# A change to a kernel

A Trainium2 kernel in raw Bass. Each change is traced through the code before it is run; then its result is given, and at the end why.

## The inputs

From the reference program:

~~~python
D_MODEL = 1024
BATCH = 1
SEQ = 256
DEPTH = 2
CHUNK = 64
Q_BLOCK = 128
MLA_HEADS = 8
MLA_NOPE = 64
MLA_ROPE = 32
MLA_V = 64
Q_LORA = 384
KV_LORA = 256
ROPE_THETA = 10000.0
SB_HEADS = 8
SB_DIM = 64
C_HEADS = 16
C_DIM = 64
LEFT_CHUNKS = 8
BAND = (LEFT_CHUNKS + 1) * CHUNK
REL_CLIP = 256
D_FF = -(-8 * D_MODEL // (3 * 256)) * 256
EVEN_IN = Q_LORA + KV_LORA + MLA_ROPE + 3 * SB_HEADS * SB_DIM
MIX_EVEN = MLA_HEADS * MLA_V + SB_HEADS * SB_DIM
MIX_ODD = C_HEADS * C_DIM
N_EVEN = (DEPTH + 1) // 2
N_ODD = DEPTH // 2
RMS_EPS = 1e-6
N_META = 16
HEAD_DIM = 64
A_Q_HEADS = D_MODEL // HEAD_DIM
A_KV_HEADS = A_Q_HEADS // 4
IDX_HEADS = 8
IDX_DIM = 64
B_HEADS = D_MODEL // HEAD_DIM
D_FF_2 = 4 * D_MODEL
BLOCK = 128
TOPK_MAX = 256
EPS = 1e-6
N_A = DEPTH // 2
N_B = DEPTH - N_A
A_Q_W = A_Q_HEADS * HEAD_DIM
A_KV_W = A_KV_HEADS * HEAD_DIM
IDX_Q_W = IDX_HEADS * IDX_DIM
A_IN_W = A_SPLITS[-1] + IDX_HEADS
B_W = B_HEADS * HEAD_DIM
KV_IN_W = 2 * B_W + B_HEADS
def setup_inputs(seed=0):
    out = dict(first_inputs(seed))
    for name, value in second_inputs(seed + 1).items():
        if name != "x":
            out[name + "_2"] = value
    return out
def setup_inputs(seed=0):
    import zlib
    import numpy as np
    out = dict(_drawn_inputs(seed))
    spreads = {}
    factors = {'ev_g_cq': 3.222,
     'ev_g_ckv': 2.731,
     'a_q_gain_2': 8.0,
     'a_k_gain_2': 8.0,
     'kv_norm_2': 8.0,
     'kv_k_gain_2': 8.0,
     'b_q_gain_2': 8.0}
    for name, (base, spread) in spreads.items():
        noise = np.random.default_rng([zlib.crc32(name.encode()), seed]).standard_normal(out[name].shape)
        drawn = base * np.exp(spread * noise) if base else spread * noise
        out[name] = __import__('jax').numpy.asarray(drawn.astype(out[name].dtype))
    for name, factor in factors.items():
        out[name] = (out[name] * factor).astype(out[name].dtype)
    return out
~~~

## The kernel

This version passes the check below. Parts that the changes do not touch are left out, as marked.

~~~python
import math
from contextlib import ExitStack
import concourse.bass as bass
import numpy as np
from concourse import mybir
ALU = mybir.AluOpType
ACT = mybir.ActivationFunctionType
AX = mybir.AxisListType
F32 = mybir.dt.float32
F32R = mybir.dt.float32r
BF16 = mybir.dt.bfloat16
P = 128
D = 1024
DC = D // P
META = 16
SEQ = 256
T = META + SEQ
# ... lines 18 to 21 left out
HD = 64
FF1 = 2816
FC1 = FF1 // P
FF2 = 4096
FC2 = FF2 // P
TOPK = 64
EPS = 1e-6
NEG = -1e30
# ... lines 30 to 33 left out
PHASES = [
# ... lines 35 to 41 stand in the diff
START = {}
# ... lines 43 to 47 left out
BSTART = {}
_n = 0
for _name, _k in PHASES:
    BSTART[_name] = _n
# ... lines 52 to 57 left out
_n = BSTART["mix"]
# ... lines 59 to 65 stand in the diff
GCOL.update(cq=80, ckv=83, aq=85, ak=86, kk=87, bq=88, fb=89, aqt=90)
# ... lines 67 to 73 stand in the diff
    CCOL[_name] = (_n, _n + _k)
# ... lines 75 to 94 left out
        self.sem, self.done, self.it, self.per, self.here = sem, 0, None, 0, 0
    def enter(self, it, per):
        self.it, self.per, self.here = it, per, 0
# ... lines 98 to 100 left out
        self.it, self.per, self.here = None, 0, 0
    def next(self):
        if self.it is None:
            self.done += 1
            return self.done
        self.here += 1
        return At(self.done + self.here, self.it, self.per).value()
def program(nc, stream, xT, metaT, gains, consts, relh, decay, out):
    with ExitStack() as ctx:
        def sb(name, cols, dt=F32):
            return ctx.enter_context(nc.sbuf_tensor(name, [P, cols], dt))
        def sem(name):
            return ctx.enter_context(nc.semaphore(name))
        def sems(names):
            return [sem(name) for name in names.split()]
# ... lines 116 to 126 left out
        c_t = sb("constants", NCONST)
# ... lines 128 to 140 stand in the diff
        def area(at, cols):
            assert at + cols <= SCR, (at, cols)
            return scr[:, at:at + cols]
        Q0, K0, V0 = 0, DC * T, 2 * DC * T
        q_all = area(Q0, DC * T).rearrange("p (c t) -> p c t", t=T)
        k_all = area(K0, DC * T).rearrange("p (c t) -> p c t", t=T)
# ... lines 147 to 149 left out
        x2_t = area(V0 + T, 3 * T).rearrange("p (b t) -> p b t", b=3)
# ... lines 151 to 154 left out
        small = sb("softmax_columns", 64)[:, :]
        yb = area(S0, 4 * T).rearrange("p (b t) -> p b t", b=4)
        y2 = area(S0 + 4 * T, 2 * T).rearrange("p (b t) -> p b t", b=2)
        ysq = area(S0 + 6 * T, 2 * T).rearrange("p (b t) -> p b t", b=2)
        E0 = S0 + 8 * T
# ... lines 160 to 164 left out
        relu_t = area(E0 + 664, 2 * T).rearrange("p (b t) -> p b t", b=2)
        mc = area(E0 + 664 + 2 * T, 2 * T).rearrange("p (b t) -> p b t", b=2)
# ... lines 167 to 173 stand in the diff
            area(K0 + 2 * T * i, 2 * T).rearrange("p (b t) -> p b t", b=2) for i in range(4))
# ... lines 175 to 185 left out
        def const(name):
            a, b = CCOL[name]
            return c_t[:, a:b]
# ... lines 189 to 200 left out
        bank = [ctx.enter_context(nc.psum_tensor(f"bank{i}", [P, 512], F32)) for i in range(8)]
# ... lines 202 to 204 left out
        consts_cast, bias_set, stored = sems("consts_cast bias_set stored")
        w_loaded = sems("w_loaded0 w_loaded1 w_loaded2 w_loaded3")
        w_hi, w_lo, w_used, evac = sems("w_hi w_lo w_used evacuated")
# ... lines 208 to 216 left out
        y_sq, y_stat, y_rstd, y_norm, y_cos, y_sin, y_turned, y_done = sems(
# ... lines 218 to 225 left out
        rel_loaded = sems("rel_loaded0 rel_loaded1")
        lat_hi, lat_lo, lat_sq, lat_stat, lat_rstd, kr_rot, kr_done = sems(
            "lat_hi lat_lo lat_sq lat_stat lat_rstd kr_rot kr_done")
# ... lines 229 to 240 stand in the diff
            return cols.stop - cols.start
# ... lines 242 to 252 left out
        def unit_mm(pe, n, dst, xhi, xlo, cols, chunks=DC, at=0, first=True, last=True, x=None, used=True, inside=None):
# ... lines 254 to 367 left out
        def x2_dve(dve, m):
            dve.scalar_tensor_tensor(out=h[:, m, FIRST], in0=h[:, m, FIRST], scalar=gain("final", m), in1=rstd[:, 1, FIRST],
                                     op0=ALU.mult, op1=ALU.mult).then_inc(x2_done, 1)
# ... lines 371 to 385 left out
        def resid_act(act, link, name, kc, cols, norm, gname, ahead=0):
# ... lines 387 to 493 left out
        def sqrelu_pool(pool, name, cols, i0, k0):
            with pool.Fori(0, FC2 // 4) as it:
                b0 = At(BSTART[name], it, 4)
                for j in range(4):
# ... lines 498 to 503 left out
# ... lines 504 to 511 stand in the diff
# ... lines 512 to 569 left out
        def proj_act(act, link, name, kind, cols, between=None, end=True):
            n_cols = width(cols)
            def body(g, k, it, trips):
                def rms(j):
                    act.wait_ge(y_stat, (g + (RFIRST[name] + j + 1)).value())
                    if (g + (OFIRST[name] + j - 1)).c > 0:
                        act.wait_ge(y_done, (g + (OFIRST[name] + j - 1)).value())
                    if (g + (RFIRST[name] + j)).c > 0:
                        act.wait_ge(y_rstd, (g + (RFIRST[name] + j)).value())
                    act.activation(lg[:, cols], bank[5 + j % 2][:, 0:n_cols], ACT.Ln, scale=1.0 / HD, bias=bias[:, 0:1]).then_inc(link.sem, 1)
                    act.wait_ge(link.sem, link.next())
                    act.activation(hr[:, j % 2, cols], lg[:, cols], ACT.Exp, scale=-0.5).then_inc(y_rstd, 1)
# ... lines 582 to 626 left out
        def proj_dve(dve, link, name, kind, cols, first=None, scale=1.0, gcol=None, norm=0, between=None):
# ... lines 628 to 663 left out
        class Heads:
            def __init__(self, name, head0, pairs, pre, q, k, v, va, add, chunk0, cols, obank=0, more=(), sbanks=((4, 5),)):
                self.sbanks = sbanks
                self.name, self.head0, self.pairs, self.pre = name, head0, pairs, pre
                self.q, self.k, self.v, self.va, self.add = q, k, v, va, add
                self.chunk0, self.cols, self.pt, self.obank = chunk0, cols, probT, bank[obank]
                self.bufs = [prob[:, 0, :], prob[:, 1, :]] + list(more)
                self.n = len(self.bufs)
                self.nmx, self.ssum, self.rinv = (
                    small[:, 24 + 12 * k:36 + 12 * k].rearrange("p (b n) -> p b n", b=6) for k in range(3))
                self.w0, self.w1 = pre + 128, pre + 256
# ... lines 675 to 715 left out
        def half(ap, i):
            return ap[64 * (i % 2):64 * (i % 2) + 64]
        def v_of(i, tile, rows=P):
            c = V0 + (i // 2) * 384 + tile * 128 + 64 * (i % 2)
            return scr[0:rows, c:c + 64]
        mla = Heads("mla", 0, 4, 0, lambda i: mq[0:96, i, :], lambda i: mk[0:96, i, :],
                    lambda i, t: scr[:, L0 + (4 + i // 2) * 256 + t * 128 + 64 * (i % 2):][:, 0:64], None,
# ... lines 723 to 735 stand in the diff
# ... lines 736 to 743 left out
        def pair_scores_pe(pe, a, s):
# ... lines 745 to 748 left out
            for i in pair:
                pe.matmul(sc[i % 2][:, 0:a.w0], a.q(i)[:, 0:128], a.k(i)[:, 0:a.w0], start=True, stop=True,
                          skip_group_check=True)
# ... lines 752 to 1022 left out
            def rms(j):
                cols = fox_cols(j)
                act.wait_ge(y_stat, r0 + j + 1)
                if j >= 2:
                    act.wait_ge(y_done, j - 1)
                act.wait_ge(y_rstd, r0 + j)
                act.activation(lg[:, cols], bank[2 + (b0 + fox_at(j)) % 2][:, 0:width(cols)], ACT.Ln, scale=1.0 / HD,
                               bias=bias[:, 0:1]).then_inc(link.sem, 1)
                act.wait_ge(link.sem, link.next())
                act.activation(hr[:, j % 2, cols], lg[:, cols], ACT.Exp, scale=-0.5).then_inc(y_rstd, 1)
# ... lines 1033 to 1174 left out
        def mix_pe(pe):
# ... lines 1176 to 1236 left out
            for j in range(4, DC):
                pe.wait_ge(evac, BSTART["out0"] + max(j - 3, 3 if j == 5 else 0))
                unit_mm(pe, At(START["out0"] + j), bank[OUT_BANKS["out0"][j]][:, 0:SEQ], ahi, alo, FIRST)
# ... lines 1240 to 1246 stand in the diff
                if m == 4:
# ... lines 1248 to 1341 left out
            dve.tensor_copy(rowsb[:, :], const("rep")).then_inc(consts_cast, 1)
            dve.wait_ge(kr_rot, 1)
            dve.tensor_tensor(kro[64:96, FIRST], bank[7][64:96, 0:SEQ], const("sinm")[64:96, :], ALU.mult).then_inc(link.sem, 1)
            dve.wait_ge(link.sem, link.next())
            dve.tensor_tensor(lyb[64:96, 1, FIRST], lyb[64:96, 0, FIRST], const("cosm")[64:96, :], ALU.mult).then_inc(link.sem, 1)
# ... lines 1347 to 1370 left out
                    dve.tensor_tensor(mq[64:96, 2 * p + i, :], swapped_q[64:96, i, :], const("sinm")[64:96, :],
                                      ALU.mult).then_inc(m_sin, 1)
# ... lines 1373 to 1409 left out
                    pool.tensor_tensor(turned[64:96, i, :], mq[64:96, 2 * p + i, :], const("cosm")[64:96, :], ALU.mult).then_inc(m_cos, 1)
# ... lines 1411 to 1470 left out
            dve.tensor_tensor(x, x, const("before").rearrange("p (c n) -> p c n", n=P), ALU.mult).then_inc(z_masked, 1)
# ... lines 1472 to 1479 left out
                dve.tensor_tensor(x, x, const("before").rearrange("p (c n) -> p c n", n=P), ALU.mult).then_inc(z_w, 1)
        def stick_out_dve(dve, s):
# ... lines 1482 to 1493 stand in the diff
        def rope_of(i):
            name, j = DSA[i]
            return ROPED[name] + j if name in ROPED else None
        SWAPS = 4 * 16
        def swapped(eng, o):
            eng.wait_ge(y_swapped[o % 4], SWAPS * (o // 4 + 1))
        def dsa_swap_sp(sp, i):
            name, j = DSA[i]
            o = rope_of(i)
            if name == "dk":
                sp.wait_ge(y_norm, rms_of(i) + 1)
                y = y2[:, rms_of(i) % 2, :]
            else:
                sp.wait_ge(evac, BSTART["ki"] + i + 1)
# ... lines 1508 to 1515 stand in the diff
            def unit(i):
                pe.wait_ge(evac, b0 + i - 3)
                if i >= 4:
                    name, j = DSA[i - 4]
                    if name in RFIRST:
# ... lines 1521 to 1529 stand in the diff
                    norm_pe(pe, BETWEEN, WHOLE)
            def first(i):
                name, j = DSA[i]
                if name == "dk":
                    pe.wait_ge(y_sq, rms_of(i) + 1)
                    pe.matmul(dsa_bank(i)[:, 0:T], const("headones"), ysq[:, rms_of(i) % 2, :], start=True, stop=True).then_inc(y_stat, 1)
# ... lines 1536 to 1548 stand in the diff
                    y, out_v = dsa_slot(i), dsa_bank(i)
                    pe.transpose(out_v[0:META, 256:384], y[:, ta:ta + META], const("ident"))
                    pe.transpose(out_v[:, 0:128], y[:, t0:t0 + 128], const("ident"))
# ... lines 1552 to 1570 stand in the diff
                    pe.matmul(bank[4 + i][:, 0:128], q[i][:, 0:128], k[i][:, 0:128], start=True, stop=True, skip_group_check=True)
                for i in range(2):
                    pe.matmul(bank[4 + i][:, 128:384], q[i][:, 128:256], k[i][:, 0:256], start=True, stop=True, skip_group_check=True)
                for i in range(2):
                    pe.matmul(bank[6 + i][0:META, 0:T], q[i][:, 256:T], k[i][:, 0:T], start=True, stop=True).then_inc(ix_ready, 1)
            a = dsa
# ... lines 1577 to 1601 stand in the diff
# ... lines 1602 to 1630 left out
        def dsa_act(act, link):
            n0, b0 = START["ki"], BSTART["ki"]
            def square(i):
# ... lines 1634 to 1637 left out
                act.activation(ysq[:, r % 2, :], dsa_slot(i), ACT.Square).then_inc(y_sq, 1)
            def rms(i):
                r = rms_of(i)
# ... lines 1641 to 1653 stand in the diff
                if r > 0:
                    act.wait_ge(y_rstd, r)
# ... lines 1656 to 1664 left out
            def index(p):
                for i in (2 * p, 2 * p + 1):
                    act.wait_ge(ix_ready, i + 1)
                    if i == 0:
                        act.wait_ge(ix_clear, 2)
                    if i > 1:
                        act.wait_ge(ix_acc, 2 * i - 1)
                    act.activation(relu_t[64:P, i % 2, 0:128], bank[4 + i % 2][64:P, 0:128], ACT.Relu).then_inc(ix_relu, 1)
                    act.activation(relu[:, i % 2, 128:384], bank[4 + i % 2][:, 128:384], ACT.Relu).then_inc(ix_relu, 1)
                    act.activation(relu_t[0:META, i % 2, :], bank[6 + i % 2][0:META, 0:T], ACT.Relu).then_inc(ix_relu, 1)
            def query(i):
                name, j = DSA[i]
                r = rope_of(i)
# ... lines 1678 to 1715 stand in the diff
# ... lines 1716 to 1729 left out
        def dsa_dve(dve, link):
            n0, b0 = START["ki"], BSTART["ki"]
            def unit(i):
# ... lines 1733 to 1767 stand in the diff
                dve.tensor_tensor(dsa_rope(i), yr[:, o % 4, :], sing if DSA[i][0] == "dq" else const("sin"), ALU.mult).then_inc(y_sin, 1)
            def second(i):
                if rope_of(i) is not None:
# ... lines 1771 to 1783 stand in the diff
                    w0, w1 = wi[:, i:i + 1], wi[:, 8 + i:9 + i]
# ... lines 1785 to 1795 left out
            for i in range(len(DSA)):
# ... lines 1797 to 1809 stand in the diff
                    dve.tensor_scalar(sing, const("sin"), gains8[:, 2:3], None, ALU.mult).then_inc(q_tables, 1)
                    dve.tensor_scalar(cosg, const("cos"), gains8[:, 0:1], None, ALU.mult).then_inc(q_tables, 1)
                if i >= 1 and DSA[i - 1][0] == "dk":
# ... lines 1813 to 1827 stand in the diff
            for s in range(10):
                if s == 2:
                    dve.wait_ge(y_sin, ROPED["dq"] + 8)
                if s < 8:
# ... lines 1832 to 1846 stand in the diff
                    tail_lo_dve(dve, s // 5)
                if s == 8:
                    split_lo(dve, At(START["out2"] + 1))
# ... lines 1850 to 1857 stand in the diff
            name, j = DSA[i]
            first = {"ki": 4 * T, "qi": 0, "dk": K0, "dq": Q0}[name]
            return scr[:, first + j * T:first + j * T + T]
        def dsa_pool(pool):
            units = [i for i in range(len(DSA)) if rope_of(i) is not None]
            def add(o):
                pool.wait_ge(y_sin, o + 1)
# ... lines 1865 to 1885 stand in the diff
            for sc, m in ((score[0][64:P, 0:128], cm[64:P]), (score[0][0:META, 256:T], cm[0:META, 0:META])) if t == 0 else (
# ... lines 1887 to 1889 left out
        def topk_step(dve, link, t, n):
# ... lines 1891 to 1899 left out
            else:
# ... lines 1901 to 1903 left out
                if t == 1:
                    dve.tensor_copy(best, sc[:, 0:8]).then_inc(ix_mask, 1)
                if t == 0:
# ... lines 1907 to 1927 stand in the diff
            pt, idn = bank[1], const("ident")
            pe.wait_ge(t_p, t + 1)
            pe.transpose(pt[0:META, 256:384], tprob[:, 256:T], idn)
            pe.transpose(pt[:, 0:128], tprob[:, 0:128], idn)
            pe.transpose(pt[:, 128:256], tprob[:, 128:256], idn).then_inc(t_pt, 1)
# ... lines 1933 to 1952 stand in the diff
            act.wait_ge(t_pt, t + 1)
# ... lines 1954 to 1959 left out
# ... lines 1960 to 1968 stand in the diff
            dve.wait_ge(link.sem, link.next())
            dve.tensor_scalar(tprob, tprob, small[:, 20 + t:21 + t], None, ALU.mult).then_inc(t_p, 1)
# ... lines 1971 to 2033 left out
        def _(sp):
# ... lines 2035 to 2065 left out
            loads(again, first)
# ... lines 2067 to 2076 stand in the diff
                    dsa_swap_sp(sp, i - 1)
# ... lines 2078 to 2084 left out
            for m in range(DC):
                sp.wait_ge(evac, BSTART["dn3"] + m + 1)
                sp.dma_start(out[:, m, :], h[:, m, META:T]).then_inc(stored, 16)
# ... lines 2088 to 2094 stand in the diff
            swiglu_pe(pe, "gu0", FIRST, 1)
# ... lines 2096 to 2162 left out
        def _(pool):
# ... lines 2164 to 2170 stand in the diff
            mix_pool(pool)
# ... lines 2172 to 2188 left out
def unit_of(w, cols, chunks=None):
    u = np.zeros((P, DC, P), w.dtype)
    k = w.shape[0] // P
    u[:, :k, :len(cols)] = w[:, cols].reshape(k, P, len(cols)).transpose(1, 0, 2)
    return u.reshape(P, UNIT)
def blocks_of(w, first, last):
    units = []
    for c in range(first, last, P):
        for r in range(0, w.shape[0], UNIT):
            units.append(unit_of(w[r:r + UNIT], np.arange(c, c + P)))
    return units
def stream_of(a):
# ... lines 2201 to 2210 left out
    for kind, first in (("q", o), ("k", o + nb)):
# ... lines 2212 to 2229 left out
    s += swiglu(1)
# ... lines 2231 to 2243 stand in the diff
    pairs = [x for pair in zip(blocks_of(w, 0, D), blocks_of(a["b_w_q_2"][0], 0, D)) for x in pair]
# ... lines 2245 to 2249 left out
def gains_of(a):
    g = np.zeros((P, NG), np.float32)
    def put(name, v):
        v = np.asarray(v)
        g[:, GCOL[name]:GCOL[name] + v.size // P] = v.reshape(-1, P).T
# ... lines 2255 to 2263 left out
def constants():
    c = np.zeros((P, NCONST), np.float32)
    def put(name, v):
        v = np.asarray(v, np.float32)
        c[:v.shape[0], CCOL[name][0]:CCOL[name][0] + v.shape[1]] = v
# ... lines 2269 to 2273 left out
    put("before", np.tile(i < j, (1, 2)))
# ... lines 2275 to 2286 left out
    put("cos", np.tile(cos, (4, 1)))
    sign = np.where(i % HD < HD // 2, -1.0, 1.0)
    put("sin", sign * np.tile(sin, (4, 1)))
# ... lines 2290 to 2292 left out
    put("cosm", np.concatenate([z, cos, cos]))
# ... lines 2294 to 2299 stand in the diff
    padded = np.concatenate([rb, np.full((rb.shape[0], 1), NEG, rb.dtype)], axis=1)
    q, k = np.arange(P)[:, None], np.arange(P)[None, :]
    near = np.where(k // 64 > q // 64, rb.shape[1], 256 + q - k)
    at = np.concatenate([near, 256 + P + q - k, near], axis=1)
    return np.ascontiguousarray(padded[:, at].reshape(8, 2, P, 3 * P).transpose(0, 2, 1, 3))
def kernel(**inputs):
# ... lines 2306 to 2315 left out
    aps = [nc.dram_tensor(n, v.shape, mybir.dt.from_np(v.dtype), kind="ExternalInput").ap() for n, v in arrays.items()]
    aps.append(nc.dram_tensor("decay", (16, T - P + T), F32, kind="Internal").ap())
# ... lines 2318 to 2322 left out
~~~

## The check

Each version is built for the chip and then run in the instruction-level simulator with its race detector on. The run must end, and the outputs must be finite and agree with the reference within bounds. A version can fail by a data race, a semaphore race, a deadlock, NaN or inf, wrong values, a read of memory that it has not written, or a refusal by the build. The simulator fills memory that was never written with NaN and refuses most reads of bytes that still belong to an earlier tile.

## Change 1, to the kernel above

~~~diff
--- before.py
+++ after.py
@@ -35,7 +35,7 @@
     ("cq", 3), ("ckv", 2), ("kr", 1), ("sv", 4), ("mix", 16), ("out0", 8),
     ("gu0", 44), ("dn0", 24),
     ("bv", 6), ("bqk", 18), ("out1", 8), ("gu1", 44), ("dn1", 24),
-    ("ki", 1), ("wi", 1), ("qi", 4), ("dk", 4), ("dv", 2), ("dq", 8), ("out2", 8), ("up2", 32), ("dn2", 32),
+    ("ki", 1), ("qi", 4), ("dk", 2), ("dv", 2), ("dq", 8), ("out2", 8), ("up2", 32), ("dn2", 32),
     ("ff", 1), ("fv", 5), ("fkq", 19), ("out3", 8), ("up3", 32), ("dn3", 32),
     ("end", AHEAD),
 ]
@@ -59,7 +59,7 @@
 for _u in MIX:
     _n += 2 if _u[0] == "m" else 1
     MIX_EVAC[_u] = _n
-DSA = [("ki", 0), ("wi", 0)] + [("qi", j) for j in range(4)] + [("dk", j) for j in range(4)] + [("dv", j) for j in range(2)] + [
+DSA = [("ki", 0)] + [("qi", j) for j in range(4)] + [("dk", j) for j in range(2)] + [("dv", j) for j in range(2)] + [
     ("dq", j) for j in range(8)]
 GAINS = ["mix0", "ffn0", "mix1", "ffn1", "final", "attn0", "mlp0", "kvn", "attn1", "mlp1"]
 GCOL = {name: DC * i for i, name in enumerate(GAINS)}
@@ -67,7 +67,7 @@
 NG = 91
 CONSTS = [("ident", 128), ("headones", 128), ("laterneg", 128), ("allneg", 128),
           ("rotm", 128), ("before", 256), ("causal", 128), ("cos", T), ("sin", T),
-          ("cosm", SEQ), ("sinm", SEQ), ("latemask", 384), ("rep", 128)]
+          ("cosm", SEQ), ("sinm", SEQ), ("latemask", 384), ("rep", 128), ("tailsel", 8)]
 CCOL = {}
 _n = 0
 for _name, _k in CONSTS:
@@ -128,13 +128,13 @@
         rstd = sb("rstd", 3 * T)[:, :].rearrange("p (c t) -> p c t", t=T)
         lg = sb("log_mean", T)
         acc = sb("sum_of_squares", T)
-        bias = sb("bias_columns", 4)
+        bias = sb("bias_columns", 3)
         gains8 = sb("gains_over_8", 3)
         ones = sb("ones", 128)
         two_gains = sb("two_gains", DC)
         rowsb = sb("rowsb", 128, BF16)
         tailmask = sb("tailmask", T, BF16)
-        wi = sb("wi", 44)
+        wi = sb("wi", 30)
         SCR = 12208
         scr = sb("scratch", SCR)
         repb = rowsb[0:16, :]
@@ -167,7 +167,10 @@
         relu = area(K0 + 4 * T, 768).rearrange("p (b n) -> p b n", b=2)
         yr = area(V0 + 4 * T, 4 * T).rearrange("p (b t) -> p b t", b=4)
         sing = area(V0 + 8 * T, T)
-        hq = area(K0 + 4 * T + 896, 160).rearrange("p (c n) -> p c n", n=20)
+        hq = area(K0 + 4 * T + 896, 32).rearrange("p (c n) -> p c n", n=4)
+        hqt = area(K0 + 2 * T, 16)
+        tailrow = area(K0 + 2 * T + 16, 8)
+        tailq = area(K0 + 2 * T + 32, 128)
         cosg = area(E0 + 1760 + 2 * T, T)
         nhq = area(E0 + 1760 + 3 * T, 32)
         gate, egate, tgate, mval = (
@@ -229,12 +232,12 @@
         m_cos, m_sin, m_qdone, m_turned, m_vstored, m_kdone = sems(
             "m_cos m_sin m_qdone m_turned m_vstored m_kdone")
         m_swapped = sems("m_swapped0 m_swapped1")
-        wi_turned, wi_done, ix_ready, ix_relu, ix_acc, ix_mask, ix_clear = sems(
-            "wi_turned wi_done ix_ready ix_relu ix_acc ix_mask ix_clear")
+        ki_copied, wi_scaled, wi_turned, wi_done, ix_ready, ix_relu, ix_acc, ix_mask, ix_clear = sems(
+            "ki_copied wi_scaled wi_turned wi_done ix_ready ix_relu ix_acc ix_mask ix_clear")
         f_exp, f_log = sems("f_exp f_log")
         q_tables, q_neg, q_eps = sems("q_tables q_neg q_eps")
-        t_q, t_s, t_max, t_exp, t_p, t_pt, t_pts, t_o, t_ohi, t_olo = sems(
-            "t_q t_s t_max t_exp t_p t_pt t_pts t_o t_ohi t_olo")
+        t_q, t_gather, t_s, t_row, t_max, t_exp, t_p, t_pt, t_pts, t_o, t_ohi, t_olo = sems(
+            "t_q t_gather t_s t_row t_max t_exp t_p t_pt t_pts t_o t_ohi t_olo")
         dve_chain, act_chain = sems("dve_chain act_chain")
         FIRST, WHOLE = slice(META, T), slice(0, T)
         def width(cols):
@@ -504,8 +507,8 @@
                     pool.tensor_tensor(hidden_at(alo_t, At(j, it, 4), cols), mval[:, j % 2, cols],
                                        hidden_at(ahi_t, At(j, it, 4), cols).bitcast(F32), ALU.subtract).then_inc(a_lo, 1)
         VFIRST = {"sv": 0, "bv": 4, "dv": 12, "fv": 14}
-        RFIRST = {"dk": 0, "dq": 4, "fkq": 12}
-        OFIRST = {"ki": 0, "qi": 1, "dk": 5, "dq": 9}
+        RFIRST = {"dk": 0, "dq": 2, "fkq": 10}
+        OFIRST = {"ki": 0, "qi": 1, "dk": 5, "dq": 7}
         VTURN = {"sv": 0, "bv": 0, "dv": 0, "fv": 3}
         LATE = {"bv": 6, "fv": 5}
         VTILES = {"sv": (META, META + 128, None), "bv": (META, META + 128, None), "dv": (0, 128, 256), "fv": (META, META + 128, 0)}
@@ -723,13 +726,13 @@
                     None, 0, FIRST, obank=5)
         band = Heads("band", 8, 8, 0, lambda i: half(q_all[:, i // 2, FIRST], i), lambda i: half(k_all[:, i // 2, FIRST], i),
                      v_of, None, None, 0, FIRST)
-        dsa = Heads("dsa", 24, 8, 0, lambda i: half(q_all[:, i // 2, 0:256], i), lambda i: half(k_all[:, i // 4, 0:256], i),
-                    lambda i, t: scr[:, V0 + (i // 8) * 384 + t * 128 + 64 * ((i // 4) % 2):][:, 0:64], None,
+        dsa = Heads("dsa", 24, 8, 0, lambda i: half(q_all[:, i // 2, 0:256], i), lambda i: half(k_all[:, i // 8, 0:256], i),
+                    lambda i, t: scr[:, V0 + (i // 8) * 384 + t * 128 + 64 * (i % 2):][:, 0:64], None,
                     None, 0, slice(0, 256), more=(relu[:, 0, :], relu[:, 1, :], area(V0 + 4 * T, 384), area(V0 + 6 * T, 384)),
                     sbanks=((2, 3), (4, 5)))
         fox = Heads("fox", 40, 8, META, lambda i: half(q_all[:, i // 2, FIRST], i), lambda i: half(k_all[:, i // 2, WHOLE], i),
                     v_of, lambda i: v_of(i, 2), None, 0, FIRST)
-        OUT_BANKS = {"out0": (0, 1, 3, 4, 2, 3, 0, 1), "out1": (2, 4, 5, 6, 2, 3, 0, 1), "out2": (2, 3, 1, 4, 2, 3, 0, 1), "out3": (3, 4, 5, 2, 3, 0, 1, 2)}
+        OUT_BANKS = {"out0": (0, 1, 3, 4, 2, 3, 0, 1), "out1": (2, 4, 5, 6, 2, 3, 0, 1), "out2": (3, 2, 1, 4, 3, 0, 1, 2), "out3": (2, 4, 5, 3, 0, 1, 2, 3)}
         for name, banks in OUT_BANKS.items():
             assert [(BSTART[name] + m) % 4 for m in range(4, 8)] == list(banks[4:])
         def out_part_pe(pe, name, a, j, c0, c1, cols):
@@ -1240,7 +1243,7 @@
         EARLY = RING + 2
         def first_act(act, link):
             act.wait_ge(gains_loaded, 16)
-            act.wait_ge(bias_set, 5)
+            act.wait_ge(bias_set, 4)
             def square(m):
                 act.activation(sq_all[:, m, FIRST], h[:, m, FIRST], ACT.Square).then_inc(squares, 1)
             for m in range(DC):
@@ -1482,12 +1485,12 @@
             dve.wait_ge(z_ohi, s + 1)
             dve.tensor_tensor(alo[:, 4 + s, FIRST], bank[2][:, 0:256], ahi[:, 4 + s, FIRST].bitcast(F32),
                               ALU.subtract).then_inc(z_olo, 1)
-        ROPED = {"ki": 0, "qi": 1, "dk": 5, "dq": 9}
+        ROPED = {"ki": 0, "qi": 1, "dk": 5, "dq": 7}
         def dsa_bank(i):
-            return bank[(BSTART["ki"] + i) % 4 if i < 18 else i - 12]
+            return bank[(BSTART["ki"] + i) % 4 if i < 15 else i - 9]
         def dsa_slot(i):
             name, j = DSA[i]
-            return yb[:, (1 + j if name == "dv" else ROPED[name] + j) % 4, :]
+            return yb[:, (3 + j if name == "dv" else ROPED[name] + j) % 4, :]
         def rms_of(i):
             name, j = DSA[i]
             return RFIRST[name] + j if name in RFIRST else None
@@ -1508,8 +1511,11 @@
                 y = dsa_slot(i)
             if o >= 4:
                 sp.wait_ge(y_sin, o - 3)
+            if name == "ki":
+                sp.wait_ge(wi_scaled, 1)
+                sp.dma_start(y[64:128, :], y[0:64, :]).then_inc(ki_copied, 16)
             for p in range(0, P, 32):
-                q = p ^ 32
+                q = (p ^ 32) % (64 if name == "ki" else P)
                 sp.dma_start(yr[p:p + 32, o % 4, :], y[q:q + 32, :]).then_inc(y_swapped[o % 4], 16)
         def dsa_pe(pe):
             n0, b0 = START["ki"], BSTART["ki"]
@@ -1521,9 +1527,9 @@
                         pe.wait_ge(y_rstd, RFIRST[name] + j + 1)
                     elif name == "dv":
                         pe.wait_ge(v_stored, VFIRST["dv"] + j + 1)
-                    elif name == "wi":
-                        pe.wait_ge(wi_done, 3)
-                if i == 18:
+                    elif name == "ki":
+                        pe.wait_ge(wi_done, 4)
+                if i == 15:
                     pe.wait_ge(ix_relu, 24)
                 unit_mm(pe, At(n0 + i), dsa_bank(i)[:, 0:T], uhi, ulo, WHOLE, x=u_chunk(BETWEEN) if i == 0 else None)
                 if i == 0:
@@ -1536,13 +1542,11 @@
                 if name == "dq":
                     pe.wait_ge(y_sq, rms_of(i) + 1)
                     sq, st = ysq[:, rms_of(i) % 2, :], dsa_bank(i)
-                    for t in range(2):
-                        pe.matmul(st[:, 288 + 2 * t:290 + 2 * t], sq[:, 128 * t:128 * t + 128], const("headones")[:, 0:128:64],
-                                  start=True, stop=True, skip_group_check=True)
-                    pe.wait_ge(q_eps, 2)
-                    pe.matmul(st[:, 292:308], const("headones"), sq[:, 256:T], start=True, stop=False, skip_group_check=True)
-                    pe.matmul(st[:, 292:308], ones[0:1, :], wi[0:1, 28:44], start=False, stop=True,
-                              skip_group_check=True).then_inc(y_stat, 1)
+                    for t in range(3):
+                        w = min(128, T - 128 * t)
+                        mm = pe.matmul(st[0:w, 288 + 2 * t:290 + 2 * t], sq[:, 128 * t:128 * t + w], const("headones")[:, 0:128:64],
+                                       start=True, stop=True, skip_group_check=True)
+                    mm.then_inc(y_stat, 1)
                 if name == "dv":
                     pe.wait_ge(evac, b0 + i + 1)
                     t0, t1, ta = VTILES["dv"]
@@ -1552,19 +1556,18 @@
                     pe.transpose(out_v[:, 128:256], y[:, t1:t1 + 128], const("ident")).then_inc(v_turned, 1)
             def second(i):
                 name, j = DSA[i]
-                if name == "wi":
-                    pe.wait_ge(evac, b0 + i + 1)
+                if name == "ki":
+                    pe.wait_ge(wi_scaled, 1)
                     for t in range(3):
                         w = min(128, T - 128 * t)
-                        pe.transpose(dsa_bank(i)[0:w, 8 * t:8 * t + 8], relu_t[0:8, 0, 128 * t:128 * t + w], const("ident")[0:8, 0:8])
-                    for t in range(2):
-                        mm = pe.transpose(dsa_bank(i)[:, 24 + t:25 + t], x2_t[0:1, 2, 128 * t:128 * t + 128], const("ident")[0:1, 0:1])
+                        pe.transpose(dsa_bank(i)[0:w, 8 * t:8 * t + 8], ysq[64:72, 0, 128 * t:128 * t + w], const("ident")[64:72, 64:72])
+                    for t in range(3):
+                        w = min(128, T - 128 * t)
+                        mm = pe.transpose(dsa_bank(i)[0:w, 24 + t:25 + t], x2_t[0:1, 2, 128 * t:128 * t + w], const("ident")[0:1, 0:1])
                     mm.then_inc(wi_turned, 1)
             def index(p):
                 pe.wait_ge(y_turned, p + 2)
-                if p == 0:
-                    pe.wait_ge(wi_done, 3)
-                else:
+                if p > 0:
                     pe.wait_ge(ix_relu, 6 * p)
                 q, k = ([half(q_all[:, c, :], i) for i in range(2)] for c in (p, 4))
                 for i in range(2):
@@ -1577,25 +1580,25 @@
             def scores(s):
                 pe.wait_ge(y_turned, ROPED["dq"] + s + 1)
                 if s == 0:
-                    pe.wait_ge(y_rstd, RFIRST["dq"] + 6)
+                    pe.wait_ge(y_rstd, RFIRST["dq"] + 5)
                 pair_scores_pe(pe, a, s)
-            for i in range(20):
+            for i in range(len(DSA)):
                 unit(i)
-                if i == 19:
+                if i == len(DSA) - 1:
                     scores(0)
                 if i >= 1:
                     first(i - 1)
                 if i >= 2:
                     second(i - 2)
-                if 5 <= i < 9:
-                    index(i - 5)
+                if 4 <= i < 8:
+                    index(i - 4)
             def part(j, chunks, first=False, last=False):
                 pe.wait_ge(t_olo, 1 if chunks[-1] < 4 and j < 2 else 2)
                 if first:
                     pe.wait_ge(s_max, 2 * (a.head0 + 14))
                 chunks_mm(pe, START["out2"] + j, bank[OUT_BANKS["out2"][j]][:, 0:T], ahi, alo, WHOLE, chunks,
                           lambda c: (o_lo, 12 + c + 1), first, last, used=last)
-            first(19)
+            first(len(DSA) - 1)
             scores(1)
             tail_scores_pe(pe, 0)
             for s in range(1, 9):
@@ -1641,13 +1644,18 @@
                 act.wait_ge(y_stat, r + 1)
                 if DSA[i][0] == "dq":
                     c, st = hq[:, DSA[i][1], :], dsa_bank(i)
+                    j = DSA[i][1]
                     for t in range(2):
                         act.activation(c[:, 2 * t:2 * t + 2], st[:, 288 + 2 * t:290 + 2 * t], ACT.Ln, scale=1.0 / HD,
-                                       bias=wi[:, 26 + t:27 + t]).then_inc(link.sem, 1)
+                                       bias=wi[:, 27 + t:28 + t]).then_inc(link.sem, 1)
                         act.wait_ge(link.sem, link.next())
-                    act.activation(c[:, 4:20], st[:, 292:308], ACT.Ln, scale=1.0 / HD).then_inc(link.sem, 1)
+                    act.activation(hqt[0:META, 2 * j:2 * j + 2], st[0:META, 292:294], ACT.Ln, scale=1.0 / HD,
+                                   bias=wi[0:META, 29:30]).then_inc(link.sem, 1)
                     act.wait_ge(link.sem, link.next())
                     act.activation(c, c, ACT.Exp, scale=-0.5).then_inc(y_rstd, 1)
+                    if j % 4 == 3:
+                        x = hqt[0:META, 2 * j - 6:2 * j + 2]
+                        act.activation(x, x, ACT.Exp, scale=-0.5).then_inc(t_q, 1)
                     return
                 if r - 1 > 0:
                     act.wait_ge(y_norm, r - 1)
@@ -1678,38 +1686,38 @@
                 act.wait_ge(w_used, n0 + i + 1)
                 if j == 0:
                     act.wait_ge(evac, b0 + i)
-                if r == 4 or r >= 13:
+                if r == 4 or r >= 11:
                     swapped(act, r - 4)
                     act.wait_ge(y_cos, r - 3)
                 if name == "dq" and j < 2:
                     act.wait_ge(v_turned, VFIRST["dv"] + j + 1)
                 if name == "dq" and 2 <= j < 4:
-                    act.wait_ge(y_norm, RFIRST["dk"] + j + 1)
+                    act.wait_ge(y_norm, RFIRST["dk"] + j - 1)
                 act.activation(dsa_slot(i), dsa_bank(i)[:, 0:T], ACT.Copy).then_inc(evac, 1)
             def epsilons():
-                act.wait_ge(wi_done, 3)
-                act.activation(wi[:, 26:28], wi[:, 24:26], ACT.Exp, bias=bias[:, 2:3]).then_inc(q_eps, 1)
-                act.activation(wi[0:1, 28:44], x2_t[0:1, 2, 256:T], ACT.Exp, bias=bias[0:1, 3:4]).then_inc(q_eps, 1)
+                act.wait_ge(wi_done, 4)
+                act.activation(wi[:, 27:29], wi[:, 24:26], ACT.Exp, bias=bias[:, 2:3]).then_inc(q_eps, 1)
+                act.activation(wi[0:META, 29:30], wi[0:META, 26:27], ACT.Exp, bias=bias[0:META, 2:3]).then_inc(q_eps, 1)
             for i in range(len(DSA)):
                 split_hi(act, At(n0 + i + AHEAD))
                 if DSA[i][0] in ("qi", "dq"):
                     query(i)
-                if i == 4:
+                if i == 5:
                     epsilons()
                 if DSA[i][0] == "dq" and DSA[i][1] == 0:
                     act.wait_ge(q_eps, 2)
                 if rms_of(i) is not None:
                     square(i)
-                if 1 <= i < 19 and rms_of(i - 1) is not None:
+                if 1 <= i < len(DSA) - 1 and rms_of(i - 1) is not None:
                     rms(i - 1)
                 if i >= 1 and DSA[i - 1][0] == "dv":
                     store(i - 1)
-                if 5 <= i < 9:
-                    index(i - 5)
+                if 4 <= i < 8:
+                    index(i - 4)
             a = dsa
             pair_biased_exp_act(act, a, 0)
-            rms(18)
-            rms(19)
+            rms(len(DSA) - 2)
+            rms(len(DSA) - 1)
             for s in range(1, 10):
                 if s < 8:
                     pair_biased_exp_act(act, a, s)
@@ -1733,35 +1741,27 @@
                 name, j = DSA[i]
                 dve.wait_ge(w_used, n0 + i + 1)
                 src, r = dsa_bank(i)[:, 0:T], rope_of(i)
-                if name == "wi":
-                    dve.tensor_tensor(relu_t[0:8, 0, :], src[0:8], rstd[0:8, 0, :], ALU.mult).then_inc(link.sem, 1)
-                    dve.wait_ge(link.sem, link.next())
-                    dve.tensor_tensor(relu_t[0:8, 0, :], relu_t[0:8, 0, :], rstd[0:8, 0, :], ALU.mult).then_inc(evac, 1)
-                    return
                 if name == "dk":
                     if j == 0:
                         dve.wait_ge(evac, b0 + i)
                     swapped(dve, r - 4)
                     dve.wait_ge(y_cos, r - 3)
                 if name == "dv":
-                    dve.wait_ge(y_sq, j + 1)
+                    swapped(dve, 3 + j)
+                    dve.wait_ge(y_cos, 4 + j)
                 dve.tensor_tensor(dsa_slot(i), src, rstd[:, 0, :], ALU.mult).then_inc(evac, 1)
+                if name == "ki":
+                    dve.wait_ge(evac, b0 + 1)
+                    dve.tensor_tensor(ysq[64:72, 0, :], dsa_slot(i)[64:72, :], rstd[64:72, 0, :], ALU.mult).then_inc(wi_scaled, 1)
             def normed(i):
-                r, o = rms_of(i), rope_of(i)
+                r = rms_of(i)
                 dve.wait_ge(y_rstd, r + 1)
-                if rms_of(i) >= 2:
-                    swapped(dve, o - 2)
-                    dve.wait_ge(y_cos, o - 1)
                 dve.scalar_tensor_tensor(out=y2[:, r % 2, :], in0=dsa_slot(i), scalar=gain("ak"), in1=hr[:, r % 2, :],
                                          op0=ALU.mult, op1=ALU.mult).then_inc(y_norm, 1)
             def negated(i):
                 j = DSA[i][1]
                 dve.wait_ge(y_rstd, rms_of(i) + 1)
                 dve.tensor_scalar(nhq[:, 4 * j:4 * j + 4], hq[:, j, 0:4], -1.0, None, ALU.mult).then_inc(q_neg, 1)
-            def tail_queries(t):
-                dve.wait_ge(y_turned, ROPED["dq"] + 4 * t + 4)
-                dve.tensor_tensor(tailq[:, 64 * t:64 * t + 64].rearrange("p (c n) -> p c n", n=META), q_all[:, 4 * t:4 * t + 4, 256:T],
-                                  hq[:, 4 * t:4 * t + 4, 4:20], ALU.mult).then_inc(t_q, 1)
             def rotated(i):
                 o = rope_of(i)
                 swapped(dve, o)
@@ -1771,13 +1771,15 @@
                     rotated(i)
                 if DSA[i][0] == "dq":
                     negated(i)
-                if DSA[i][0] == "wi":
+            def weights(i):
+                if DSA[i][0] == "ki":
                     dve.wait_ge(wi_turned, 1)
                     k = 8 ** -0.5 * HD ** -0.5
                     dve.tensor_scalar(wi[:, 0:16], dsa_bank(i)[:, 0:16], k, None, ALU.mult).then_inc(wi_done, 1)
                     dve.wait_ge(wi_done, 1)
                     dve.tensor_scalar(wi[0:META, 0:8], dsa_bank(i)[0:META, 16:24], k, None, ALU.mult).then_inc(wi_done, 1)
                     dve.tensor_copy(wi[:, 24:26], dsa_bank(i)[:, 24:26]).then_inc(wi_done, 1)
+                    dve.tensor_copy(wi[0:META, 26:27], dsa_bank(i)[0:META, 26:27]).then_inc(wi_done, 1)
             def index(p):
                 for i in (2 * p, 2 * p + 1):
                     dve.wait_ge(ix_relu, 3 * (i + 1))
@@ -1797,13 +1799,13 @@
                 if i == 0:
                     dve.memset(relu_t, 0.0).then_inc(ix_clear, 1)
                     dve.wait_ge(ix_clear, 1)
-                if 6 <= i < 10:
-                    if i == 6:
+                if 5 <= i < 9:
+                    if i == 5:
                         dve.wait_ge(ix_clear, 2)
-                    index(i - 6)
+                    index(i - 5)
                 if DSA[i][0] not in ("qi", "dq"):
                     unit(i)
-                if i < 18:
+                if i < 15:
                     split_lo(dve, At(n0 + i + AHEAD))
                 if i == 2:
                     dve.memset(score[0], NEG).then_inc(ix_clear, 1)
@@ -1813,15 +1815,15 @@
                     normed(i - 1)
                 if i >= 2 and DSA[i - 2][0] != "dk":
                     second(i - 2)
-                if 2 <= i < 6:
-                    x2_dve(dve, 2 * (i - 2))
-                    x2_dve(dve, 2 * (i - 2) + 1)
-                if i == 18:
-                    tail_queries(0)
-                for n in range(2 * TOPK_STEPS * (i - 10) // 10, 2 * TOPK_STEPS * (i - 9) // 10):
+                if i == 3:
+                    weights(0)
+                if 1 <= i < 5:
+                    x2_dve(dve, 2 * (i - 1))
+                    x2_dve(dve, 2 * (i - 1) + 1)
+                for n in range(2 * TOPK_STEPS * (i - 9) // 8, 2 * TOPK_STEPS * (i - 8) // 8):
                     if n >= 0:
                         topk_step(dve, link, n // TOPK_STEPS, n % TOPK_STEPS)
-                if DSA[i - 2][0] == "dk":
+                if i >= 2 and DSA[i - 2][0] == "dk":
                     second(i - 2)
             a = dsa
             dve.wait_ge(ix_mask, 3)
@@ -1832,15 +1834,15 @@
                     for i in (2 * s, 2 * s + 1):
                         biased_max_dve(dve, a, i)
                 if s == 5:
-                    tail_max_dve(dve, 1)
+                    tail_max_dve(dve, link, 1)
                 if 3 <= s <= 8:
                     out_lo(dve, a, s - 3)
                 if 1 <= s <= 8:
                     pair_scale_dve(dve, link, a, s - 1)
                 if s == 1:
-                    second(18)
-                    second(19)
-                    tail_max_dve(dve, 0)
+                    second(len(DSA) - 2)
+                    second(len(DSA) - 1)
+                    tail_max_dve(dve, link, 0)
                 if s in (2, 6):
                     tail_norm_dve(dve, link, s // 4)
                 if s in (4, 8):
@@ -1850,8 +1852,6 @@
                     split_lo(dve, At(START["out2"] + 2))
                 if s >= 8:
                     out_lo(dve, a, s - 2)
-                if s == 2:
-                    tail_queries(1)
                 if s == 8:
                     split_lo(dve, At(START["out2"] + AHEAD))
         def dsa_rope(i):
@@ -1865,21 +1865,30 @@
                 pool.wait_ge(y_cos, o + 1)
                 dst = dsa_rope(units[o])
                 pool.tensor_tensor(dst, dst, mc[:, o % 2, :], ALU.add).then_inc(y_turned, 1)
+            def gather(t):
+                pool.wait_ge(y_turned, ROPED["dq"] + 4 * t + 4)
+                pool.tensor_copy(tailq[:, 64 * t:64 * t + 64].rearrange("p (c n) -> p c n", n=META),
+                                 q_all[:, 4 * t:4 * t + 4, 256:T]).then_inc(t_gather, 1)
             for o, i in enumerate(units):
                 if o >= 2:
                     add(o - 2)
                     pool.wait_ge(y_turned, o - 1)
+                if o == ROPED["dq"] + 6:
+                    gather(0)
                 if DSA[i][0] == "dk":
                     pool.wait_ge(y_norm, rms_of(i) + 1)
                     y = y2[:, rms_of(i) % 2, :]
                 else:
                     pool.wait_ge(evac, BSTART["ki"] + i + 1)
                     y = dsa_slot(i)
+                if DSA[i][0] == "ki":
+                    pool.wait_ge(ki_copied, 16)
                 if DSA[i][0] == "dq":
                     pool.wait_ge(q_tables, 2)
                 pool.tensor_tensor(mc[:, o % 2, :], y, cosg if DSA[i][0] == "dq" else const("cos"), ALU.mult).then_inc(y_cos, 1)
             add(len(units) - 2)
             add(len(units) - 1)
+            gather(1)
         TOPK_STEPS = TOPK // 8 + 2
         def add_causal(dve, link, t):
             cm = const("causal")
@@ -1907,21 +1916,21 @@
                     dve.tensor_copy(tailmask[0:META, :], sc[0:META]).then_inc(ix_mask, 1)
                     dve.wait_ge(ix_mask, 1)
                     dve.tensor_copy(sc[0:64, 0:128], const("causal")[0:64, :]).then_inc(ix_mask, 1)
-        tailq = area(E0 + 1760, 128)
         tprob = area(E0 + 664, T)
         tprobT = area(S0 + 4 * T, 384)
         def tail_scores_pe(pe, t):
             s = bank[1]
             pe.wait_ge(t_q, t + 1)
+            pe.wait_ge(t_gather, t + 1)
             if t:
                 pe.wait_ge(t_olo, t)
             else:
                 pe.wait_ge(y_rstd, RFIRST["dq"] + 4)
             pe.wait_ge(ix_mask, 1)
-            for r in range(4):
-                g, par = 2 * t + r // 2, r % 2
-                q = tailq[64 * par:64 * par + 64, 32 * g:32 * g + 32]
-                pe.matmul(s[32 * r:32 * r + 32, 0:T], q, k_all[64 * par:64 * par + 64, g, 0:T], start=True, stop=False,
+            pe.matmul(s[:, 272:280], const("rep")[0:META, :], hqt[0:META, 8 * t:8 * t + 8], start=True, stop=True, skip_group_check=True)
+            for b in range(2):
+                rows = slice(64 * b, 64 * b + 64)
+                pe.matmul(s[rows, 0:T], tailq[rows, 64 * t:64 * t + 64], k_all[rows, t, 0:T], start=True, stop=False,
                           skip_group_check=True)
             pe.matmul(s[:, 0:T], repb, tailmask[0:META, :], start=False, stop=True, skip_group_check=True).then_inc(t_s, 1)
         def tail_turn_pe(pe, t):
@@ -1933,20 +1942,18 @@
         def tail_values_pe(pe, t):
             o = bank[1][:, 384:512]
             pe.wait_ge(t_pts, 2 * (t + 1))
-            for half_t in range(2):
-                for tile, rows, par in ((0, P, 0), (0, P, 1), (1, P, 0), (1, P, 1), (2, META, 0), (2, META, 1)):
-                    r = 2 * half_t + par
-                    g = 2 * t + half_t
-                    dst = o[64 * par:64 * par + 64, 32 * half_t:32 * half_t + 32]
-                    c = V0 + (g // 2) * 384 + tile * 128 + 64 * (g % 2)
-                    mm = pe.matmul(dst, scr[0:rows, c:c + 64], tprobT[0:rows, 128 * tile + 32 * r:128 * tile + 32 * r + 32],
+            for tile, rows in ((0, P), (1, P), (2, META)):
+                for b in range(2):
+                    c = V0 + t * 384 + tile * 128 + 64 * b
+                    mm = pe.matmul(o[64 * b:64 * b + 64, 0:64], scr[0:rows, c:c + 64],
+                                   tprobT[0:rows, 128 * tile + 64 * b:128 * tile + 64 * b + 64],
                                    start=tile == 0, stop=tile == 2, skip_group_check=True)
             mm.then_inc(t_o, 1)
         def tail_exp_act(act, t):
             act.wait_ge(t_max, t + 1)
             if t > 0:
                 act.wait_ge(t_pt, t)
-            act.activation(tprob, bank[1][:, 0:T], ACT.Exp, bias=small[:, 16 + t:17 + t],
+            act.activation(tprob, bank[1][:, 0:T], ACT.Exp, bias=small[:, 60 + t:61 + t], scale=small[:, 22 + t:23 + t],
                            accum_out=small[:, 18 + t:19 + t]).then_inc(t_exp, 1)
         def tail_copy_act(act, t):
             pt = bank[1]
@@ -1960,9 +1967,14 @@
         def tail_out_act(act, t):
             act.wait_ge(t_o, t + 1)
             act.activation(ahi[:, 4 * t:4 * t + 4, 256:T], tail_out(t), ACT.Copy).then_inc(t_ohi, 1)
-        def tail_max_dve(dve, t):
+        def tail_max_dve(dve, link, t):
             dve.wait_ge(t_s, t + 1)
-            dve.tensor_reduce(small[:, 16 + t:17 + t], bank[1][:, 0:T], AX.X, ALU.max, negate=True).then_inc(t_max, 1)
+            dve.tensor_tensor(tailrow, bank[1][:, 272:280], const("tailsel"), ALU.mult).then_inc(link.sem, 1)
+            dve.tensor_reduce(small[:, 16 + t:17 + t], bank[1][:, 0:T], AX.X, ALU.max, negate=True).then_inc(t_row, 1)
+            dve.wait_ge(link.sem, link.next())
+            dve.tensor_reduce(small[:, 22 + t:23 + t], tailrow, AX.X, ALU.max).then_inc(t_row, 1)
+            dve.wait_ge(t_row, 2 * t + 2)
+            dve.tensor_tensor(small[:, 60 + t:61 + t], small[:, 16 + t:17 + t], small[:, 22 + t:23 + t], ALU.mult).then_inc(t_max, 1)
         def tail_norm_dve(dve, link, t):
             dve.wait_ge(t_exp, t + 1)
             dve.reciprocal(small[:, 20 + t:21 + t], small[:, 18 + t:19 + t]).then_inc(link.sem, 1)
@@ -2067,10 +2079,10 @@
             for n in range(first, n0 + lead):
                 load(n)
             for i in range(len(DSA)):
-                if i == 18:
-                    dsa_swap_sp(sp, 18)
-                    dsa_swap_sp(sp, 19)
-                elif i < 18 and rope_of(i) is not None and DSA[i][0] != "dk":
+                if i == 15:
+                    dsa_swap_sp(sp, 15)
+                    dsa_swap_sp(sp, 16)
+                elif i < 15 and rope_of(i) is not None and DSA[i][0] != "dk":
                     dsa_swap_sp(sp, i)
                 load(n0 + lead + i)
                 if i >= 1 and DSA[i - 1][0] == "dk":
@@ -2088,7 +2100,7 @@
             sp.wait_ge(stored, 16 * DC)
         @block.tensor
         def _(pe):
-            pe.wait_ge(bias_set, 5)
+            pe.wait_ge(bias_set, 4)
             first_pe(pe)
             pe.wait_ge(consts_cast, 4)
             mix_pe(pe)
@@ -2164,7 +2176,6 @@
             pool.memset(bias[:, 0:1], EPS).then_inc(bias_set, 1)
             pool.memset(bias[:, 1:2], 1.0).then_inc(bias_set, 1)
             pool.memset(bias[:, 2:3], math.log(EPS)).then_inc(bias_set, 1)
-            pool.memset(bias[:, 3:4], math.log(HD * EPS)).then_inc(bias_set, 1)
             pool.memset(ones[:, :], 1.0).then_inc(bias_set, 1)
             pool.memset(probTA[:, :], 0.0).then_inc(v_cleared, 1)
             norm_pool(pool, 0, FIRST)
@@ -2231,13 +2242,11 @@
     w = a["a_w_in_2"][0]
     q, k, v, qi, ki = D, D + 256, D + 512, D + 1024, D + 1088
     two = np.arange(HD)
-    s.append(unit_of(w, np.concatenate([qi + two, qi + two])))
-    s.append(unit_of(w, np.arange(ki, ki + 8)))
+    paired = np.concatenate([HD * h + two for c in range(2) for r in range(4) for h in (8 * c + r, 8 * c + 4 + r)])
+    s.append(unit_of(w, np.concatenate([qi + two, np.arange(ki, ki + 8)])))
     s += blocks_of(w, v, qi)
-    for g in range(4):
-        s.append(unit_of(w, np.concatenate([q + HD * g + two, q + HD * g + two])))
-    s += blocks_of(w, k, v) + blocks_of(w, 0, D)
-    s += blocks_of(a["a_w_out_2"][0], 0, D) + blocks_of(a["mlp_w1_2"][0], 0, FF2) + blocks_of(a["mlp_w2_2"][0], 0, D)
+    s += blocks_of(w, q, k) + blocks_of(w, k, v) + blocks_of(w[:, paired], 0, D)
+    s += blocks_of(a["a_w_out_2"][0][paired], 0, D) + blocks_of(a["mlp_w1_2"][0], 0, FF2) + blocks_of(a["mlp_w2_2"][0], 0, D)
     w = a["kv_w_2"]
     s.append(unit_of(w, np.arange(2 * D, 2 * D + 16)))
     values = blocks_of(w, D, 2 * D)
@@ -2294,6 +2303,8 @@
     put("sinm", np.concatenate([z, -sin, sin]))
     late = np.where((i < 64) & (j >= 64), NEG, 0.0)
     put("latemask", np.concatenate([late, np.zeros((P, P)), late], axis=1))
+    r = np.arange(P)[:, None]
+    put("tailsel", np.arange(8)[None, :] == 2 * (r % 64 // META) + r // 64)
     put("rep", (np.arange(P)[None, :] % META) == np.arange(META)[:, None])
     return c
 def bias_tiles(rb):
~~~

### Trace

1. Hunks.
- `PHASES`, `DSA`: `wi` removed, `dk` 4→2. Indices: ki 0, qi 1–4, dk 5–6, dv 7–8, dq 9–16.
- `CONSTS`, allocations: `tailsel`; `bias` 3, `wi` 30; `hqt`, `tailrow`, `tailq` from K0+2T.
- New semaphores `ki_copied`, `wi_scaled`, `t_gather`, `t_row`.
- `RFIRST`, `OFIRST`, `ROPED`: dq ropes 7–14, dq rms 2–9, fkq 10.
- `dsa` head mapping, `OUT_BANKS`, `bias_set` 4, `dsa_bank`, `dsa_slot`.
- SP: copy of the ki half, swap sources.
- PE: tail statistic, weight transposes, loop bounds.
- ACT: `hqt`, slot waits, `epsilons` at i=5.
- DVE: `ysq[64:72]`, `weights`, `x2_dve` and top-k ranges.
- Pool: `gather`.
- Tail scores, values, exp, max; host weights permuted.

2. Banks. Old `out2` gives BSTART["out2"]%4=2 with 20 units, so BSTART["ki"]%4=2. Now (2+17)%4=3, matching (3,0,1,2); `out3` moves from 3 to 0, matching (0,1,2,3). Both asserts hold. Bank 2 serves i=0,4,8,12; bank 3 1,5,9,13; bank 0 2,6,10,14; bank 1 3,7,11; units 15, 16 take banks 6, 7 after `ix_relu` 24. `scores(0)` writes banks 2, 3: the last reader is rms(13), r=6, and the wait is `y_rstd` 2+5=7. Tail 0 writes bank 1: last reader rms(11) raises `y_rstd` to 5, the wait is 6. The waits around `out2`/`out3` and the fox banks are left out.

3. Slots of `yb`: ki 0; qi 1,2,3,0; dk 1,2; dv 3,0; dq 3,0,1,2,3,0,1,2. dv0 follows qi2 (rope 3): `swapped(dve, 3)`, `y_cos` 4. dv1 follows qi3: `swapped(dve, 4)`, `y_cos` 5. dq0, dq1 wait `v_turned`; dq2, dq3 wait `y_norm` 1, 2; dq4 (r=11) waits swap 7 and `y_cos` 8. The waits removed from `normed` guarded reuse of `y2`, and two dk units use each half once.

4. The ki slot. Can the copy into `y[64:128]` overtake the read of rows 64:72? `sp.wait_ge(wi_scaled, 1)` precedes it. Swap sources are 32, 0, 32, 0, never the copy's destination. Pool reads the whole slot after `ki_copied` 16, and qi3 overwrites after `y_cos` 1 and swap 0. `dve.wait_ge(evac, b0 + 1)` orders the DVE's own write; ACT's next `evac` increment waits for the same value, so only ki can meet it. The product is src·rstd², as required before.

5. `ysq[64:72, 0]`. PE reads it after `wi_scaled`; `square(5)` overwrites it. In ACT's trip i=5 `epsilons()` comes first and waits `wi_done` 4, which follows `wi_turned`. Bank 2 is reused by unit(4) after `wi_done` 4, and this also replaces the wait removed from `index(0)`. `wi[0:META,26]` is written in `weights`; columns 27–29 are written in `epsilons` and read after `q_eps` 2.

6. Row tiles. `second(0)` issues three transposes from partitions 64:72 and then three from partition 0 into bank 2 with no wait. The Trainium skill, "PSUM — Partial Sum Buffer", states that TensorE writes from different row tiles of one tiling mode into one bank and quadrant collide. The adjacent pair across the row change has widths 16 and 128, so its shapes differ; writes of equal shape have other transposes between them. Whether these overlap in time, the Trainium skill does not say. The conflict stays possible, not certain. The `rep` matmul (16 rows) and the b=1 matmul (64 rows from partition 64) also differ in shape.

7. Progress. PE unit(4) needs `weights(0)` (DVE i=3), which needs `second(0)` (PE i=2). `index(0)` needs `y_turned` 2: add(1), `y_sin` 2 from DVE i=3. `index(3)` at PE i=7 needs add(4) at o=6, after `y_norm` 1: normed(5) at DVE i=6 ← rms(5) ← first(5) at PE i=6. DVE index(p) at i=5+p trails ACT index(p) at i=4+p. `scores(0)` needs `y_turned` 8, from rotated(9) at DVE i=11. `gather(0)` at o=13 needs 11 with 12 issued; `gather(1)` needs 15 of 15 ropes. `split_lo` for i<15 ends at the same offset from `out2` (17−3). `bias_set` has four increments. No cycle appears.

8. Top-k: i=9 gives n=0,1; i=12 gives 7..9; i=16 ends at 19. The first step follows index(3) at i=8.

9. Head mapping. Chunk 4c+r holds heads 8c+r and 8c+4+r, whose KV heads are 2c and 2c+1: halves 0 and 1 of key chunk c=i//8, and value columns 64·(i%2). `blocks_of(w, q, k)` gives two units; `a_w_out_2` rows take the same `paired` order.

10. Tail. Score row 64b+16c+n needs `hqt[n, 8t+2c+b]`; `rep` replicates row r%16 and `tailsel` picks column 2c+b. The values are positive, so the max selects it. The exponent is scale·s − scale·max, and masked entries stay hugely negative. Each Ln into `hqt` is waited through `link` before the Exp that raises `t_q`. Columns 272:280 lie beyond T=272; later `start=True` clears bits only, and the mask matmul adds onto both halves, whose bits were just set. `tail_turn_pe` overwrites 256:384 after `t_p`, which follows `t_max`. `t_row` 2t+2 orders both reductions and the rewrite of `tailrow`. Value groups b=0, 1 occupy different quadrants, with output column 16c+n. `tailq` and the keys are covered by `t_gather`. Other uses of `small[:, 22:24]` and 60:62 are not printed.

11. `x2_dve` starts one trip earlier, after unit(0) has waited `w_used` n0+1. The lines ordering `rstd[:, 1]` are left out. SBUF allocations shrink by 7 columns net.

12. No printed line gives a certain fault. The row-tile change in bank 2 is the one open possibility, followed by unprinted waits that depend on the shifted BSTART. The riskiest new ordered access is the overwrite of `ysq[64:72, 0]` by `square(5)`, closed by `act.wait_ge(wi_done, 4)` in `epsilons`. The version is expected to pass.

Verdict before the run: it passes the check (chance of passing: 66 in 100).

### Result

The version failed with a data race.

~~~text
PsumBankConflict: PSUM bank conflict (core 0): PE WRITE(bank2) and the earlier PE WRITE(bank2) both use PSUM bank 2, partitions 0-31, and nothing orders them: the earlier instruction is PE instruction #5031 and engine PE is only synchronized with PE instructions through #4980. PSUM collision: two Tensor Engine matmuls from different row tiles (stationary operands at SBUF partitions 64 and 0, tiling mode 32x128) write the same PSUM bank quadrant (partitions 0-15 and 0-127) without ordering. The PE array runs different row tiles of one tiling mode concurrently; on trn2 this is NRT error 1004 (PSUM_COLLISION) at 4 or more fp32 columns per matmul and silently wrong sums at 1-2 columns.
Prior Instruction I-4353 :  PE Matmult out=[dt.float32@bank2_set+16:[[512, 16], [1, 8]]] in=[dt.float32@constants_set+166464:[[2600, 8], [1, 8]], dt.float32@scratch_set+790624:[[12208, 8], [1, 16]]] start_tensor_calc=True stop_tensor_calc=True is_transpose=True tile_size=(32, 32) tile_position=(64, 0) 
Current Instruction I-4354 :  PE Matmult out=[dt.float32@bank2_set+24:[[512, 128], [1, 1]]] in=[dt.float32@constants_set:[[2600, 1], [1, 1]], dt.float32@scratch_set+5168:[[12208, 1], [1, 128]]] start_tensor_calc=True stop_tensor_calc=True is_transpose=True tile_size=(32, 128) tile_position=(0, 0) 
~~~

## Trying a fix

Step 6 named this pair in `second(0)`: I-4353 is the `t == 2` transpose from `ysq[64:72]`, tile (64, 0); I-4354 the first from `x2_t`, tile (0, 0); both write bank2, quadrant 0-31. Differing widths do not order them; a completion wait must.

~~~diff
--- before.py
+++ after.py
@@ -1561,5 +1561,7 @@
                     for t in range(3):
                         w = min(128, T - 128 * t)
-                        pe.transpose(dsa_bank(i)[0:w, 8 * t:8 * t + 8], ysq[64:72, 0, 128 * t:128 * t + w], const("ident")[64:72, 64:72])
+                        mm = pe.transpose(dsa_bank(i)[0:w, 8 * t:8 * t + 8], ysq[64:72, 0, 128 * t:128 * t + w], const("ident")[64:72, 64:72])
+                    mm.then_inc(wi_turned, 1)
+                    pe.wait_ge(wi_turned, 1)
                     for t in range(3):
                         w = min(128, T - 128 * t)
@@ -1774,5 +1776,5 @@
             def weights(i):
                 if DSA[i][0] == "ki":
-                    dve.wait_ge(wi_turned, 1)
+                    dve.wait_ge(wi_turned, 2)
                     k = 8 ** -0.5 * HD ** -0.5
                     dve.tensor_scalar(wi[:, 0:16], dsa_bank(i)[:, 0:16], k, None, ALU.mult).then_inc(wi_done, 1)
~~~

The third weight transpose now raises `wi_turned` on completion, and PE waits for it before changing row tiles, so all three are ordered before the `x2_t` group. That group raises the count to 2, which `weights` now awaits. PE waits only on its own issued work, so no cycle arises. The remaining risk lies in unprinted waits and uses of `small` or the shifted banks, which the first fault may have hidden. Chance of passing: 68 in 100.

The patched version passed the check.

The run confirms that ordering the two groups of transposes removes the conflict and that the check finds no second fault behind it; the patched version was not run on a chip. The patch cures the fault: one real wait lies between the row tiles. It gives up only the overlap of the `x2_t` transposes with the end of the `ysq` ones, and no part of the change.

## Why change 1 failed

The rule, in the message and in the Trainium skill, "PSUM — Partial Sum Buffer": different row tiles of one tiling mode may not write one bank and quadrant at once, and queue order does not separate them. Before the change the first group read `relu_t[0:8, 0, ...]`, so both groups used row tile 0.

A chip is likely harmed too (not run): the skill measured error 1004 or silently wrong sums. It speaks of one tiling mode; the message puts the 16-wide and the 128-wide transpose into one, 32x128, and the 128-wide transposes of both groups match in width and were equally unordered.

The trace in hindsight. Step 6 found the lines and the rule, then let them go: "so its shapes differ" and "The conflict stays possible, not certain." It took the widths and an intervening transpose as grounds for doubt, without checking that either gives order. One 16-wide transpose alone separated the 128-wide writes at t=1 and t=0. The check failed the pair because nothing orders it, without asking whether the two writes overlap in time. On the overlap that step 6 left open, the message says: "The PE array runs different row tiles of one tiling mode concurrently".

Step 12's "No printed line gives a certain fault" is false for the same reason, since the lines of `second(0)` are printed. It ranked this pair first yet forecast a pass.

The second suspicion of step 6, the `rep` matmul beside the b=1 matmul in bank 1, stands in the patched version too, and the check passed it; on a chip it is not run. The counts of steps 2, 3, 8 and 11 recount correctly.

To carry over. When a change adds a matmul or transpose, or moves an operand of one to another start partition (here 0 to 64), list the TensorE writes into the same PSUM bank and quadrant, and look for a completion wait or an explicit drain between those of different row tiles of one tiling mode. A different output width or an instruction in between is not such a wait.
